# Two-layer trunk: three-branch attention, then multi-window pooling, each with gated FFN

A Trainium2 kernel in Tile, and a series of changes to it. Each change is traced through the code, then its result is given.

The kernel streams every weight outside `small` as blocks of up to 1024 columns through `wraw` on the SyncEngine's DMA queue. `emit_split` copies most blocks into `whi` with ScalarE and puts the remainder into `wlo` with VectorE, while `ahead` keeps three split blocks and five loads in advance. `gemm` multiplies those blocks by activations held as a first half and a remainder half, accumulating 128 by 256 results in the two PSUM slots of the tag `acc`. The attention stage opens `first` for setup and then `hp` and `psA` for the 32 heads; the feed-forward and pooling stages follow in their own pools. Tile generates the semaphores from the accesses to each tile, and a slot is reused only after the earlier tile's accessors are done.

## The inputs

The reference program's inputs, by name, type and shape:

~~~text
x: float32 [1, 256, 2048]
norm_mix: float32 [2, 2048]
norm_ffn: float32 [2, 2048]
norm_final: float32 [2048]
rel_bias: float32 [32, 32]
nsa_w_in: float32 [1, 2048, 5088]
nsa_pos_k: float32 [1, 32, 96]
nsa_pos_v: float32 [1, 32, 64]
nsa_ck_w1: float32 [1, 3072, 256]
nsa_ck_b1: float32 [1, 256]
nsa_ck_w2: float32 [1, 256, 96]
nsa_cv_w1: float32 [1, 2048, 256]
nsa_cv_b1: float32 [1, 256]
nsa_cv_w2: float32 [1, 256, 64]
nsa_w_out: float32 [1, 2048, 2048]
pool_w_in: float32 [1, 2048, 2048]
pool_w_grp: float32 [1, 4, 512, 512]
pool_scale: float32 [1, 2048]
pool_w_out: float32 [1, 2048, 2048]
ffn_w_gu: float32 [2, 2048, 11264]
ffn_w_down: float32 [2, 5632, 2048]
~~~

## The kernel

This version passes the check below.

~~~python
import math
from contextlib import ExitStack
import numpy as np
import concourse.bass as bass
import concourse.tile as tile
from concourse import mybir
from concourse.masks import make_identity
F32 = mybir.dt.float32
F32R = mybir.dt.float32r
AF = mybir.ActivationFunctionType
OP = mybir.AluOpType
AX = mybir.AxisListType
P = 128
D = 2048
S = 256
KC = D // P
NH = 32
G = 4
HG = NH // G
DK = 96
DV = 64
CB = 32
CS = 16
CH = 256
NC = S // CS - 1
DFF = 5632
FT = DFF // P
EPS = 1e-6
NEG = -1e30
WINDOWS = (2, 4, 8, 16)
BLK = 1024
VG = 304
QT = NH // 4 * 3
VPAD = (2 * G + 1) * DV
_c = 0
COLS = {}
for _n, _w in (
    ("g_mix0", KC), ("g_mix1", KC), ("g_ffn0", KC), ("g_ffn1", KC), ("g_fin", KC), ("scale", KC),
    ("b1k", 2), ("b1v", 2), ("posk", CB), ("posv", CB // 2), ("w2k", 2 * DK), ("w2v", 2 * DV),
    ("valid", 2 * CS), ("tbl", NH), ("onehot", S),
):
    COLS[_n] = (_c, _c + _w)
    _c += _w
NSMALL = _c
def nsa_pool_trunk(ctx, tc, xT, small, invcnt, w_qk, w_vg, w1k, w1v, w_o, p_in, p_grp, p_out,
                   gu, down, out):
    nc = tc.nc
    ctx.enter_context(nc.allow_non_contiguous_dma(reason="overlapping rows of the bias"))
    cst = ctx.enter_context(tc.tile_pool(name="cst", bufs=1))
    wp = ctx.enter_context(tc.tile_pool(name="wp", bufs=3))
    xgp = ctx.enter_context(tc.tile_pool(name="xgp", bufs=1))
    tmp = ctx.enter_context(tc.tile_pool(name="tmp", bufs=2))
    mm = ctx.enter_context(tc.tile_pool(name="mm", bufs=2, space=bass.MemoryType.PSUM))
    RAW, SPL = 5, 3
    stream = []
    for j in range(11):
        for b in range(2):
            stream.append(("split", w_qk[j, :, b * BLK:(b + 1) * BLK], P, BLK))
    for b in range(8):
        stream.append(("raw", w1k[:, b * BLK:(b + 1) * BLK], DK, BLK))
    for b in range(4):
        stream.append(("raw", w1v[:, b * BLK:(b + 1) * BLK], P, BLK))
    VB = (3, 3, 3, 3, 2, 2)
    for e in range(2):
        k0 = 0
        for n in VB:
            stream.append(("split", w_vg[e, :, k0 * VG:(k0 + n) * VG], P, n * VG))
            k0 += n
    def tiles(w, n, sizes):
        for j in range(n):
            k0 = 0
            for s in sizes:
                stream.append(("split", w[j, :, k0 * P:(k0 + s) * P], P, s * P))
                k0 += s
    tiles(w_qk[11:], QT, (8, 8))
    tiles(w_o, KC, (8, 8))
    DB = (8, 8, 8, 8, 6, 6)
    tiles(gu[0], 2 * FT, (8, 8))
    tiles(down[0], KC, DB)
    for j in range(4):
        if j:
            for b in range(2):
                stream.append(("split", p_grp[j - 1, :, b * BLK:(b + 1) * BLK], P, BLK))
        tiles(p_in[4 * j:4 * j + 4], 4, (8, 8))
    for b in range(2):
        stream.append(("split", p_grp[3, :, b * BLK:(b + 1) * BLK], P, BLK))
    tiles(p_out, KC, (8, 8))
    tiles(gu[1], 2 * FT, (8, 8))
    tiles(down[1], KC, DB)
    raws, parts = {}, {}
    state = {"dma": 0, "split": 0, "used": 0}
    def emit_dma(b):
        kind, src, p, n = stream[b]
        t = wp.tile([P, BLK], F32, name="wraw", bufs=RAW)
        nc.sync.dma_start(t[:p, :n], src)
        raws[b] = t
    def emit_split(b):
        kind, src, p, n = stream[b]
        if kind == "raw":
            return
        t = raws.pop(b)
        hi = wp.tile([P, BLK], F32, name="whi", bufs=SPL)
        lo = wp.tile([P, BLK], F32, name="wlo", bufs=SPL)
        nc.scalar.activation(hi[:, :n], t[:, :n], AF.Copy)
        nc.vector.tensor_tensor(lo[:, :n], t[:, :n], hi[:, :n].bitcast(F32), op=OP.subtract)
        parts[b] = (hi, lo)
    def ahead(b):
        while state["split"] < min(len(stream), b + SPL):
            while state["dma"] <= state["split"]:
                emit_dma(state["dma"])
                state["dma"] += 1
            emit_split(state["split"])
            state["split"] += 1
        while state["dma"] < min(len(stream), b + RAW):
            emit_dma(state["dma"])
            state["dma"] += 1
    def next_block():
        b = state["used"]
        ahead(b)
        state["used"] += 1
        return raws.pop(b) if stream[b][0] == "raw" else parts.pop(b)
    def product(ps, hi, lo, x, first, last, cols=S):
        nc.tensor.matmul(ps, hi, x[:, 0:cols], start=first, stop=last)
    def gemm(rhs, sizes=(8, 8)):
        ps = mm.tile([P, 512], F32, name="acc")[:, :S]
        k, n = 0, sum(sizes)
        for s in sizes:
            hi, lo = next_block()
            for i in range(s):
                product(ps, hi[:, i * P:(i + 1) * P], lo[:, i * P:(i + 1) * P], rhs[k],
                        k == 0, k == n - 1)
                k += 1
        return ps
    sm = cst.tile([P, NSMALL], F32, name="sm")
    nc.scalar.dma_start(sm, small)
    def col(name, i=None, p=P):
        a, b = COLS[name]
        return sm[:p, a:b] if i is None else sm[:p, a + i:a + i + 1]
    ident = cst.tile([P, P], F32, name="ident")
    make_identity(nc, ident)
    ones = cst.tile([P, P], F32, name="ones")
    nc.vector.memset(ones, 1.0)
    xg = [xgp.tile([P, 2 * S], F32, name=f"xg{c}") for c in range(KC)]
    rst = xgp.tile([P, S], F32, name="rst")
    def rsqrt_of(y, ps, n, tag):
        a = tmp.tile([P, n], F32, name="na" + tag, bufs=1)
        t = tmp.tile([P, n], F32, name="nt" + tag, bufs=1)
        nc.vector.tensor_scalar(a, ps, 1.0 / D, EPS, op0=OP.mult, op1=OP.add)
        nc.vector.reciprocal(t, a)
        nc.scalar.activation(y, t, AF.Sqrt)
        nc.vector.tensor_tensor(t, y, y, op=OP.mult)
        nc.vector.tensor_tensor(t, t, a, op=OP.mult)
        nc.vector.tensor_scalar(t, t, -0.5, 1.5, op0=OP.mult, op1=OP.add)
        nc.vector.tensor_tensor(y, y, t, op=OP.mult)
    def spread(c, x, gain):
        nc.scalar.activation(xg[c][:, :S], x, AF.Copy, scale=col(gain, c))
        nc.vector.scalar_tensor_tensor(xg[c][:, S:], x, col(gain, c), xg[c][:, :S].bitcast(F32),
                                       op0=OP.mult, op1=OP.subtract)
    def squares(c, x, acc):
        sq = tmp.tile([P, S], F32, name="sq")
        if c == 0:
            nc.gpsimd.tensor_tensor(acc, x, x, op=OP.mult)
        else:
            nc.gpsimd.tensor_tensor(sq, x, x, op=OP.mult)
            nc.gpsimd.tensor_tensor(acc, acc, sq, op=OP.add)
    def row_factors(acc):
        ps = mm.tile([P, 512], F32, name="acc")[:, :S]
        nc.tensor.matmul(ps, ones, acc, start=True, stop=True)
        rsqrt_of(rst, ps, S, "r")
    op = ctx.enter_context(ExitStack())
    o_pool = op.enter_context(tc.tile_pool(name="o_pool", bufs=1, side="right"))
    oT = [o_pool.tile([P, 2 * S], F32, name=f"oT{c}") for c in range(KC)]
    at = ctx.enter_context(ExitStack())
    ap = at.enter_context(tc.tile_pool(name="ap", bufs=1, reuse_waits="tile"))
    kt = {a: ap.tile([DK, G, 528], F32R, name=f"kt{a}") for a in "hl"}
    v0 = {a: ap.tile([P, 2, VPAD], F32R, name=f"v0{a}") for a in "hl"}
    v1 = ap.tile([P, 2, VPAD], F32, name="v1")
    vc = ap.tile([NC, VPAD], F32, name="vc")
    gates = ap.tile([P, NH, 6], F32, name="gates")
    rcol = ap.tile([P, 2], F32, name="rcol")
    rstq = ap.tile([P, S], F32, name="rstq")
    for t in (kt["h"], kt["l"], v0["h"], v0["l"], v1, vc):
        nc.gpsimd.memset(t.bitcast(F32) if t.dtype == F32R else t, 0.0)
    with tc.tile_pool(name="first", bufs=1, reuse_waits="tile") as fp:
        acc = fp.tile([P, 4, S], F32, name="acc0")
        for q in range(4):
            x4 = fp.tile([P, 4, S], F32, name="x4", bufs=2)
            nc.scalar.dma_start(x4, xT[q * 512:(q + 1) * 512, :].rearrange("(c p) t -> p c t", p=P))
            if q == 0:
                ahead(0)
            for c in range(4):
                spread(4 * q + c, x4[:, c, :], "g_mix0")
            if q == 0:
                nc.scalar.activation(acc, x4, AF.Square)
            else:
                s4 = fp.tile([P, 4, S], F32, name="s4")
                nc.scalar.activation(s4, x4, AF.Square)
                nc.vector.tensor_tensor(acc, acc, s4, op=OP.add)
        nc.vector.tensor_tensor(acc[:, 0:2], acc[:, 0:2], acc[:, 2:4], op=OP.add)
        nc.vector.tensor_tensor(acc[:, 0], acc[:, 0], acc[:, 1], op=OP.add)
        row_factors(acc[:, 0])
        nc.vector.tensor_scalar(rstq, rst, DK ** -0.5, None, op0=OP.mult)
        pc = mm.tile([P, 512], F32, name="acc")[:, :2]
        for t in range(2):
            nc.tensor.matmul(pc[:, t:t + 1], acc[:, 0, t * P:(t + 1) * P], ones[:, 0:1], start=True,
                             stop=True)
        rsqrt_of(rcol, pc, 2, "c")
        pr = mm.tile([P, 512], F32, name="acc")[:NH, :S]
        nc.tensor.matmul(pr, col("tbl", p=NH), col("onehot", p=NH), start=True, stop=True)
        rrow = fp.tile([NH, 512], F32, name="rrow")
        nc.vector.memset(rrow[:, S:], NEG)
        nc.vector.tensor_copy(rrow[:, :S], pr)
        skew = tc.dram_tile([P, NH, 512], F32, name="skew")
        nc.scalar.dma_start(skew.rearrange("i h v -> h i v"),
                            rrow[:, None, :].to_broadcast([NH, P, 512]))
        kc = fp.tile([DK, G, S], F32, name="kc")
        def heads(ps, j, dst, fac):
            nc.vector.tensor_tensor(dst[:, j, :], ps[:DK], fac[:DK], op=OP.mult)
            nc.vector.tensor_tensor(dst[32 * j:32 * j + 32, 3, :], ps[DK:], fac[DK:], op=OP.mult)
        for j in range(3):
            heads(gemm(xg), j, kc, rst)
        vcT = fp.tile([P, CS // 2, G, CS], F32, name="vcT")
        for j in range(2):
            ps = gemm(xg).rearrange("p (c i k) -> p i c k", i=CS // 2, k=2)
            f = rst.rearrange("p (c i k) -> p i c k", i=CS // 2, k=2)
            for g in range(2):
                a = slice(g * DV, (g + 1) * DV)
                for k in range(2):
                    nc.vector.tensor_tensor(vcT[k * DV:(k + 1) * DV, :, 2 * j + g, :],
                                            ps[a, :, :, k], f[a, :, :, k], op=OP.mult)
        kab, vab = [], []
        for u in range(2):
            t = fp.tile([DK, CS, G * CS], F32, name=f"kab{u}")
            w = col("posk", p=DK)[:, u * CS:(u + 1) * CS]
            for g in range(G):
                nc.gpsimd.tensor_tensor(t[:, :, g * CS:(g + 1) * CS],
                                        kc[:, g, :].rearrange("d (c j) -> d j c", j=CS),
                                        w[:, :, None].to_broadcast([DK, CS, CS]), op=OP.add)
            kab.append(t)
            t = fp.tile([P, CS // 2, G * CS], F32, name=f"vab{u}")
            w = col("posv")[:, u * CS // 2:(u + 1) * CS // 2]
            nc.gpsimd.tensor_tensor(t, vcT.rearrange("p i g c -> p i (g c)"),
                                    w[:, :, None].to_broadcast([P, CS // 2, G * CS]), op=OP.add)
            vab.append(t)
        for br in range(2):
            kf = fp.tile([DK, G, S], F32, name="kf", bufs=2)
            for j in range(3):
                heads(gemm(xg), j, kf, rst)
            src = kf.rearrange("d g (u s) -> d g u s", u=2)
            for u in range(2):
                dst = {a: kt[a][:, :, CS + u * S + br * P:CS + u * S + br * P + P] for a in "hl"}
                nc.scalar.activation(dst["h"], src[:, :, u], AF.Copy)
                nc.vector.tensor_tensor(dst["l"], src[:, :, u], dst["h"].bitcast(F32), op=OP.subtract)
        def hidden(ab, nj, p, bias, tag):
            ps = [mm.tile([P, 512], F32, name="acc")[:, :G * NC] for _ in range(2)]
            for j in range(nj):
                if j % 4 == 0:
                    w = next_block()
                u, i = divmod(j, nj // 2)
                x = ab[u].rearrange("p i (g c) -> p i g c", g=G)[:, i, :, u:u + NC]
                for h in range(2):
                    o = (j % 4) * CH + h * P
                    nc.tensor.matmul(ps[h], w[:p, o:o + P], x, start=j == 0, stop=j == nj - 1)
            hid = fp.tile([P, 2, G * NC], F32, name="hid" + tag)
            for h in range(2):
                nc.scalar.activation(hid[:, h], ps[h], AF.Gelu_apprx_tanh, bias=col(bias, h))
            return hid
        hk = hidden(kab, CB, DK, "b1k", "k")
        pk = mm.tile([P, 512], F32, name="acc")[:DK, :G * NC]
        w2 = col("w2k").rearrange("p (h d) -> p h d", h=2)
        for h in range(2):
            nc.tensor.matmul(pk, w2[:, h], hk[:, h], start=h == 0, stop=h == 1)
        src = pk.rearrange("d (g n) -> d g n", g=G)
        nc.scalar.activation(kt["h"][:, :, :NC], src, AF.Copy)
        nc.vector.tensor_tensor(kt["l"][:, :, :NC], src, kt["h"][:, :, :NC].bitcast(F32),
                                op=OP.subtract)
        hv = hidden(vab, CB // 2, P, "b1v", "v")
        pv = mm.tile([P, 512], F32, name="acc")[:NC, :G * DV]
        w2 = col("w2v").rearrange("p (h d) -> p h d", h=2)
        for g in range(G):
            for h in range(2):
                nc.tensor.matmul(pv[:, g * DV:(g + 1) * DV], hv[:, h, g * NC:(g + 1) * NC], w2[:, h],
                                 start=h == 0, stop=h == 1)
        def values(t):
            return t[:, DV:].rearrange("p (g z d) -> p g z d", g=G, z=2)[:, :, 0, :]
        nc.scalar.activation(values(vc), pv.rearrange("n (g d) -> n g d", g=G), AF.Copy)
        for br in range(2):
            ps = [mm.tile([P, 512], F32, name="acc")[:, :VG] for _ in range(2)]
            k = 0
            for n in VB:
                hi, lo = next_block()
                for i in range(n):
                    w = [a[:, i * VG:(i + 1) * VG] for a in (hi, lo)]
                    for t in range(2):
                        x = [xg[k][:, a * S + t * P:a * S + t * P + P] for a in range(2)]
                        nc.tensor.matmul(ps[t], x[0], w[0], start=k == 0, stop=k == KC - 1)
                    k += 1
            src = [p[:, :G * DV].rearrange("s (g d) -> s g d", g=G) for p in ps]
            h0, l0 = (values(v0[a][:, br]) for a in "hl")
            nc.scalar.activation(h0, src[0], AF.Copy, scale=rcol[:, 0:1])
            for g in range(G):
                nc.vector.scalar_tensor_tensor(l0[:, g], src[0][:, g], rcol[:, 0:1],
                                               h0[:, g].bitcast(F32), op0=OP.mult, op1=OP.subtract)
            nc.scalar.activation(values(v1[:, br]), src[1], AF.Copy, scale=rcol[:, 1:2])
            for t in range(2):
                places = ((0, 32, 0, 4 + 1 - t), (32, 48, 0, 2 - 2 * t)) if br == 0 else (
                    (0, 16, 16, 2 - 2 * t), (16, 48, 0, 3 - 2 * t))
                for a, b, h, k in places:
                    nc.scalar.activation(gates[:, h:h + b - a, k], ps[t][:, G * DV + a:G * DV + b],
                                         AF.Sigmoid, scale=rcol[:, t:t + 1])
    hp = at.enter_context(tc.tile_pool(name="hp", bufs=2, reuse_waits="tile"))
    psA = at.enter_context(tc.tile_pool(name="psA", bufs=1, space=bass.MemoryType.PSUM))
    bias = {}
    def load_bias(h):
        bias[h] = hp.tile([P, 384], F32, name="bias", bufs=3)
        nc.sync.dma_start(bias[h], bass.AP(tensor=skew.tensor, offset=skew.offset + h * 512 + 127,
                                           ap=[[NH * 512 - 1, P], [1, 384]]))
    def view(t, off, dims):
        return bass.AP(tensor=t.tensor, offset=t.offset + off, ap=[list(t.ap[0])] + dims)
    def scores(h, qh, ql):
        g, a = h // HG, h % 4
        ps = psA.tile([P, 3, 512], F32, name="ps_s")
        for bank, tok, c0, n in ((0, P, 0, 272), (1, P, 272, S), (2, 0, 0, 272)):
            q = [t[:, a, tok:tok + P] for t in (qh, ql)]
            k = [kt[t][:, g, c0:c0 + n] for t in "hl"]
            o = ps[:, bank, :n]
            nc.tensor.matmul(o, q[0], k[0], start=True, stop=False)
            nc.tensor.matmul(o, q[0], k[1], start=False, stop=False)
            nc.tensor.matmul(o, q[1], k[0], start=False, stop=True)
        b = bias.pop(h)
        if h + 3 < NH:
            load_bias(h + 3)
        p = hp.tile([P, 800], F32, name="prob", bufs=3)
        nc.vector.tensor_tensor(view(p, 0, [[S, 2], [P, 2], [1, P]]),
                                view(ps, CS, [[P, 2], [512 - CS, 2], [1, P]]),
                                view(b, 0, [[0, 2], [P, 2], [1, P]]), op=OP.add)
        nc.vector.tensor_tensor(view(p, 512, [[P, 2], [1, P]]),
                                view(ps, 1024 + CS, [[P, 2], [1, P]]),
                                view(b, P, [[0, 2], [1, P]]), op=OP.add)
        nc.vector.tensor_tensor(view(p, 768, [[CS, 2], [1, NC]]),
                                view(ps, 0, [[1024, 2], [1, NC]]),
                                view(b, CB - 1, [[P, 2], [CS, NC]]), op=OP.add)
        mx = hp.tile([P, 6], F32, name="mx")
        su = hp.tile([P, 6], F32, name="su")
        nc.vector.tensor_reduce(mx[:, 0:2], view(p, 0, [[S, 2], [1, S]]), axis=AX.X, op=OP.max,
                                negate=True)
        nc.vector.tensor_reduce(mx[:, 2:4], view(p, 512, [[P, 2], [1, P]]), axis=AX.X, op=OP.max,
                                negate=True)
        nc.vector.tensor_reduce(mx[:, 4:6], view(p, 768, [[CS, 2], [1, NC]]), axis=AX.X, op=OP.max,
                                negate=True)
        pieces = ((0, S), (S, S), (512, P), (640, P), (768, NC), (768 + CS, NC))
        for i, (o, n) in enumerate(pieces):
            nc.scalar.activation(p[:, o:o + n], p[:, o:o + n], AF.Exp, bias=mx[:, i:i + 1],
                                 accum_out=su[:, i:i + 1])
        nc.vector.reciprocal(su, su)
        nc.vector.tensor_tensor(su, su, gates[:, h, :], op=OP.mult)
        for i, (o, n) in enumerate(pieces[:4]):
            nc.vector.tensor_scalar(p[:, o:o + n], p[:, o:o + n], su[:, i:i + 1], None, op0=OP.mult)
        for i, (o, n) in list(enumerate(pieces))[4:]:
            m = col("valid")[:, (i - 4) * CS:(i - 4) * CS + NC]
            nc.vector.scalar_tensor_tensor(p[:, o:o + n], p[:, o:o + n], su[:, i:i + 1], m,
                                           op0=OP.mult, op1=OP.mult)
        return p
    def turned(p):
        ps = psA.tile([P, 1024], F32, name="ps_t")
        for i, o in enumerate((512, 0, 640, S, P, S + P)):
            nc.tensor.transpose(ps[:, i * P:(i + 1) * P], p[:, o:o + P], ident)
        for i, o in enumerate((768 + CS, 768)):
            nc.tensor.transpose(ps[:NC, 768 + i * P:768 + (i + 1) * P], p[:, o:o + NC], ident)
        th = hp.tile([P, 512], F32R, name="th", bufs=3)
        tl = hp.tile([P, 512], F32R, name="tl", bufs=3)
        t1 = hp.tile([P, S], F32, name="t1", bufs=3)
        tcm = hp.tile([NC, S], F32, name="tcm", bufs=3)
        nc.scalar.activation(th, ps[:, :512], AF.Copy)
        nc.vector.tensor_tensor(tl, ps[:, :512], th.bitcast(F32), op=OP.subtract)
        nc.scalar.activation(t1, ps[:, 512:768], AF.Copy)
        nc.vector.tensor_copy(tcm, ps[:NC, 768:])
        return th, tl, t1, tcm
    def outputs(h, po, th, tl, t1, tcm):
        g, odd = h // HG, h % 2
        c = DV * (2 * g + 1 - odd)
        for br in range(2):
            va, vb, vd = (t[:, br, c:c + P] for t in (v0["h"], v0["l"], v1))
            xa, xb = th[:, br * S:(br + 1) * S], tl[:, br * S:(br + 1) * S]
            nc.tensor.matmul(po, va, xa, start=not odd and br == 0, stop=False)
            nc.tensor.matmul(po, va, xb, start=False, stop=False)
            nc.tensor.matmul(po, vb, xa, start=False, stop=False)
            nc.tensor.matmul(po[:, P:], vd, t1[:, br * P:(br + 1) * P], start=False, stop=False)
        nc.tensor.matmul(po, vc[:, c:c + P], tcm, start=False, stop=bool(odd))
    for h in range(3):
        load_bias(h)
    for q in range(NH // 4):
        qf = hp.tile([DK, 4, S], F32, name="qf", bufs=1)
        for j in range(3):
            heads(gemm(xg), j, qf, rstq)
        qh = hp.tile([DK, 4, S], F32R, name="qh")
        ql = hp.tile([DK, 4, S], F32R, name="ql")
        nc.scalar.activation(qh, qf, AF.Copy)
        nc.vector.tensor_tensor(ql, qf, qh.bitcast(F32), op=OP.subtract)
        for h in range(4 * q, 4 * q + 4):
            t = turned(scores(h, qh, ql))
            if h % 2 == 0:
                po = psA.tile([P, 512], F32, name="ps_o")[:, :S]
            outputs(h, po, *t)
            if h % 2:
                o = oT[h // 2]
                nc.scalar.activation(o[:, :S], po, AF.Copy)
                nc.vector.tensor_tensor(o[:, S:], po, o[:, :S].bitcast(F32), op=OP.subtract)
    at.close()
    xp = ctx.enter_context(tc.tile_pool(name="xp", bufs=1, reuse_waits="tile"))
    x = [xp.tile([P, S], F32, name=f"x{c}") for c in range(KC)]
    acc = xp.tile([P, S], F32, name="acc1")
    for c in range(KC):
        nc.sync.dma_start(x[c], xT[c * P:(c + 1) * P, :])
    def add_to_x(c, ps, gain):
        nc.vector.tensor_tensor(x[c], ps, x[c], op=OP.add)
        if gain:
            spread(c, x[c], gain)
        squares(c, x[c], acc)
    def ffn(gain, fpool):
        hid = [fpool.tile([P, 2 * S], F32, name=f"hid{f}") for f in range(FT)]
        for f in range(FT):
            pg = gemm(xg)
            pu = gemm(xg)
            a = tmp.tile([P, S], F32, name="gate")
            b = tmp.tile([P, S], F32, name="up")
            nc.vector.tensor_tensor(a, pg, rst, op=OP.mult)
            nc.scalar.activation(a, a, AF.Silu)
            nc.vector.tensor_tensor(b, pu, rst, op=OP.mult)
            nc.gpsimd.tensor_tensor(b, a, b, op=OP.mult)
            nc.scalar.activation(hid[f][:, :S], b, AF.Copy)
            nc.vector.tensor_tensor(hid[f][:, S:], b, hid[f][:, :S].bitcast(F32), op=OP.subtract)
        for c in range(KC):
            add_to_x(c, gemm(hid, DB), gain)
    for c in range(KC):
        add_to_x(c, gemm(oT), "g_ffn0")
    op.close()
    row_factors(acc)
    with tc.tile_pool(name="f0", bufs=1, reuse_waits="tile") as fpool:
        ffn("g_mix1", fpool)
    row_factors(acc)
    with tc.tile_pool(name="pl", bufs=1, reuse_waits="tile") as pl:
        icnt = pl.tile([P, 4, S], F32, name="icnt")
        nc.sync.dma_start(icnt, invcnt)
        pooled = [pl.tile([P, 2 * S], F32, name=f"pooled{c}") for c in range(KC)]
        mixed = [pl.tile([P, 2 * S], F32, name=f"mixed{c}") for c in range(KC)]
        us = [pl.tile([P, CS + S], F32, name=f"u{i}") for i in range(3)]
        for u in us:
            nc.gpsimd.memset(u[:, :CS], 0.0)
        def pool_chunk(c):
            g = c // 4
            ps = gemm(xg)
            u = us[c % 3]
            nc.vector.tensor_tensor(u[:, CS:], ps, rst, op=OP.mult)
            src, n = u, 1
            while n < WINDOWS[g]:
                t = pl.tile([P, CS + S], F32, name=f"sum{n}", bufs=2)
                lo = CS - (WINDOWS[g] - 2 * n)
                nc.gpsimd.tensor_tensor(t[:, lo:], src[:, lo:], src[:, lo - n:CS + S - n], op=OP.add)
                src, n = t, 2 * n
            m = pl.tile([P, S], F32, name="mean", bufs=2)
            nc.gpsimd.tensor_tensor(m, src[:, CS:], icnt[:, g], op=OP.mult)
            nc.gpsimd.tensor_tensor(m, m, u[:, CS:], op=OP.subtract)
            nc.scalar.activation(pooled[c][:, :S], m, AF.Copy)
            nc.vector.tensor_tensor(pooled[c][:, S:], m, pooled[c][:, :S].bitcast(F32),
                                    op=OP.subtract)
        def mix_group(g):
            for b in range(2):
                hi, lo = next_block()
                for j in range(2):
                    c = 4 * g + 2 * b + j
                    ps = mm.tile([P, 512], F32, name="acc")[:, :S]
                    for k in range(4):
                        o = (4 * j + k) * P
                        product(ps, hi[:, o:o + P], lo[:, o:o + P], pooled[4 * g + k], k == 0, k == 3)
                    nc.scalar.activation(mixed[c][:, :S], ps, AF.Copy, scale=col("scale", c))
                    nc.vector.scalar_tensor_tensor(mixed[c][:, S:], ps, col("scale", c),
                                                   mixed[c][:, :S].bitcast(F32), op0=OP.mult,
                                                   op1=OP.subtract)
        for g in range(4):
            if g:
                mix_group(g - 1)
            for c in range(4 * g, 4 * g + 4):
                pool_chunk(c)
        mix_group(3)
        for c in range(KC):
            add_to_x(c, gemm(mixed), "g_ffn1")
    row_factors(acc)
    with tc.tile_pool(name="f1", bufs=1, reuse_waits="tile") as fpool:
        ffn(None, fpool)
    row_factors(acc)
    with tc.tile_pool(name="last", bufs=1, reuse_waits="tile") as lp:
        for q in range(4):
            o = lp.tile([P, 4, S], F32, name=f"o{q}")
            for c in range(4):
                k = 4 * q + c
                nc.vector.scalar_tensor_tensor(o[:, c], x[k], col("g_fin", k), rst, op0=OP.mult,
                                               op1=OP.mult)
            nc.sync.dma_start(out[q * 512:(q + 1) * 512, :].rearrange("(c p) t -> p c t", p=P), o)
def _buckets():
    n = np.arange(S)
    big = 16 + (np.log(np.maximum(n, 1).astype(np.float32) / np.float32(16))
                / np.float32(math.log(8.0)) * np.float32(16)).astype(np.int32)
    return np.where(n < 16, n, np.minimum(big, 31))
def _lay_out(i):
    f = np.float32
    def block(w):
        k, n = w.shape
        return np.ascontiguousarray(
            w.reshape(k // P, P, n // P, P).transpose(2, 1, 0, 3).reshape(n // P, P, -1))
    def fours(w, width=DK):
        cols = []
        for q in range(w.shape[1] // (4 * width)):
            for j in range(3):
                cols.append(np.arange((4 * q + j) * width, (4 * q + j + 1) * width))
                cols.append((4 * q + 3) * width + np.arange(32 * j, 32 * j + 32))
        return w[:, np.concatenate(cols)]
    w = np.asarray(i["nsa_w_in"])[0]
    at = np.cumsum([0, NH * DK, G * DK, G * DV, G * DK, G * DV, G * DK, G * DV, 3 * NH])
    q, kc, vc, ks, vs, kw, vw, g = (w[:, a:b] for a, b in zip(at[:-1], at[1:]))
    a = {}
    a["w_qk"] = block(np.concatenate([fours(kc), vc, fours(ks), fours(kw), fours(q)], axis=1))
    vg = np.stack([np.concatenate([vs, g[:, :48]], 1), np.concatenate([vw, g[:, 48:]], 1)])
    a["w_vg"] = np.ascontiguousarray(
        vg.reshape(2, KC, P, VG).transpose(0, 2, 1, 3).reshape(2, P, KC * VG))
    a["w1k"] = np.ascontiguousarray(
        np.asarray(i["nsa_ck_w1"])[0].reshape(CB, DK, CH).transpose(1, 0, 2).reshape(DK, -1))
    a["w1v"] = np.ascontiguousarray(
        np.asarray(i["nsa_cv_w1"])[0].reshape(CB // 2, P, CH).transpose(1, 0, 2).reshape(P, -1))
    a["w_o"] = block(np.asarray(i["nsa_w_out"])[0])
    a["p_in"] = block(np.asarray(i["pool_w_in"])[0])
    a["p_out"] = block(np.asarray(i["pool_w_out"])[0])
    grp = np.asarray(i["pool_w_grp"])[0]
    a["p_grp"] = np.stack([block(x).transpose(1, 0, 2).reshape(P, -1) for x in grp])
    gu = np.asarray(i["ffn_w_gu"])
    a["gu"] = np.stack([
        np.stack([block(x[:, :DFF]), block(x[:, DFF:])], 1).reshape(2 * FT, P, -1) for x in gu])
    a["down"] = np.stack([block(x) for x in np.asarray(i["ffn_w_down"])])
    a["xT"] = np.ascontiguousarray(np.asarray(i["x"])[0].T)
    sm = np.zeros((P, NSMALL), f)
    def put(name, v):
        lo, hi = COLS[name]
        sm[:v.shape[0], lo:hi] = v
    def cols(v):
        return np.asarray(v).reshape(-1, P).T
    for k in range(2):
        put(f"g_mix{k}", cols(i["norm_mix"][k]))
        put(f"g_ffn{k}", cols(i["norm_ffn"][k]))
    put("g_fin", cols(i["norm_final"]))
    put("scale", cols(i["pool_scale"][0]))
    put("b1k", cols(i["nsa_ck_b1"][0]))
    put("b1v", cols(i["nsa_cv_b1"][0]))
    put("posk", np.asarray(i["nsa_pos_k"])[0].T)
    put("posv", np.asarray(i["nsa_pos_v"])[0].reshape(CB // 2, P).T)
    put("w2k", np.asarray(i["nsa_ck_w2"])[0].reshape(2, P, DK).transpose(1, 0, 2).reshape(P, -1))
    put("w2v", np.asarray(i["nsa_cv_w2"])[0].reshape(2, P, DV).transpose(1, 0, 2).reshape(P, -1))
    put("tbl", np.asarray(i["rel_bias"]))
    ends = np.arange(NC) * CS + CB - 1
    valid = np.zeros((P, 2, CS), f)
    for t in range(2):
        valid[:, 1 - t, :NC] = (t * P + np.arange(P))[:, None] >= ends
    put("valid", valid.reshape(P, -1))
    put("onehot", (_buckets()[::-1][None, :] == np.arange(NH)[:, None]).astype(f))
    a["small"] = sm
    cnt = np.stack([np.minimum(np.arange(S) + 1, n) for n in WINDOWS]).astype(f)
    a["invcnt"] = np.ascontiguousarray(np.broadcast_to((f(1) / cnt)[None], (P, 4, S)))
    return a
_INS = ["xT", "small", "invcnt", "w_qk", "w_vg", "w1k", "w1v", "w_o", "p_in", "p_grp", "p_out", "gu",
        "down"]
def kernel(**inputs):
    import concourse.bacc as _bacc
    from concourse.bass_utils import run_bass_kernel_spmd as _run
    laid = _lay_out(inputs)
    nc = _bacc.Bacc("TRN2", target_bir_lowering=False, num_devices=1)
    arrays, args = {}, []
    for name in _INS:
        a = np.ascontiguousarray(laid[name])
        arrays[f"in_{name}"] = a
        args.append(nc.dram_tensor(f"in_{name}", a.shape, mybir.dt.from_np(a.dtype),
                                   kind="ExternalInput").ap())
    out = nc.dram_tensor("out_T", (D, S), F32, kind="ExternalOutput").ap()
    with tile.TileContext(nc) as tc, ExitStack() as ctx:
        nsa_pool_trunk(ctx, tc, *args, out)
    r = _run(nc, [arrays], core_ids=[0])
    return np.ascontiguousarray(np.asarray(r.results[0]["out_T"]).T).reshape(1, S, D)
~~~

## The check

Each version is built for the chip and then run in the instruction-level simulator with its race detector on. The run must end, and the outputs must be finite and agree with the reference within bounds. A version can fail by a data race (a PSUM bank conflict among them), a semaphore race, a deadlock, NaN or inf, wrong values, a read of memory that it has not written, or a refusal by the build. The simulator fills memory that was never written with NaN and refuses most reads of bytes that still belong to an earlier tile. Tile gives a tile its slot at its first write; tiles of one tag take their slots in the order in which the code first writes them, while other ready work may be reordered; a deadlock over slots is found when the kernel is built.

## Change 1, to the kernel above

~~~diff
--- before.py
+++ after.py
@@ -99,8 +99,8 @@
         if kind == "raw":
             return
         t = raws.pop(b)
-        hi = wp.tile([P, BLK], F32, name="whi", bufs=SPL)
-        lo = wp.tile([P, BLK], F32, name="wlo", bufs=SPL)
+        hi = wp.tile([P, BLK], F32R, name="whi", bufs=SPL)
+        lo = wp.tile([P, BLK], F32R, name="wlo", bufs=SPL)
         nc.scalar.activation(hi[:, :n], t[:, :n], AF.Copy)
         nc.vector.tensor_tensor(lo[:, :n], t[:, :n], hi[:, :n].bitcast(F32), op=OP.subtract)
         parts[b] = (hi, lo)
@@ -120,7 +120,9 @@
         state["used"] += 1
         return raws.pop(b) if stream[b][0] == "raw" else parts.pop(b)
     def product(ps, hi, lo, x, first, last, cols=S):
-        nc.tensor.matmul(ps, hi, x[:, 0:cols], start=first, stop=last)
+        nc.tensor.matmul(ps, hi, x[:, 0:cols], start=first, stop=False)
+        nc.tensor.matmul(ps, hi, x[:, cols:2 * cols], start=False, stop=False)
+        nc.tensor.matmul(ps, lo, x[:, 0:cols], start=False, stop=last)
     def gemm(rhs, sizes=(8, 8)):
         ps = mm.tile([P, 512], F32, name="acc")[:, :S]
         k, n = 0, sum(sizes)
@@ -140,11 +142,11 @@
     make_identity(nc, ident)
     ones = cst.tile([P, P], F32, name="ones")
     nc.vector.memset(ones, 1.0)
-    xg = [xgp.tile([P, 2 * S], F32, name=f"xg{c}") for c in range(KC)]
+    xg = [xgp.tile([P, 2 * S], F32R, name=f"xg{c}") for c in range(KC)]
     rst = xgp.tile([P, S], F32, name="rst")
     def rsqrt_of(y, ps, n, tag):
-        a = tmp.tile([P, n], F32, name="na" + tag, bufs=1)
-        t = tmp.tile([P, n], F32, name="nt" + tag, bufs=1)
+        a = tmp.tile([P, S], F32, name="na" + tag, bufs=1)[:, :n]
+        t = tmp.tile([P, S], F32, name="nt" + tag, bufs=1)[:, :n]
         nc.vector.tensor_scalar(a, ps, 1.0 / D, EPS, op0=OP.mult, op1=OP.add)
         nc.vector.reciprocal(t, a)
         nc.scalar.activation(y, t, AF.Sqrt)
@@ -169,7 +171,7 @@
         rsqrt_of(rst, ps, S, "r")
     op = ctx.enter_context(ExitStack())
     o_pool = op.enter_context(tc.tile_pool(name="o_pool", bufs=1, side="right"))
-    oT = [o_pool.tile([P, 2 * S], F32, name=f"oT{c}") for c in range(KC)]
+    oT = [o_pool.tile([P, 2 * S], F32R, name=f"oT{c}") for c in range(KC)]
     at = ctx.enter_context(ExitStack())
     ap = at.enter_context(tc.tile_pool(name="ap", bufs=1, reuse_waits="tile"))
     kt = {a: ap.tile([DK, G, 528], F32R, name=f"kt{a}") for a in "hl"}
@@ -184,7 +186,7 @@
     with tc.tile_pool(name="first", bufs=1, reuse_waits="tile") as fp:
         acc = fp.tile([P, 4, S], F32, name="acc0")
         for q in range(4):
-            x4 = fp.tile([P, 4, S], F32, name="x4", bufs=2)
+            x4 = fp.tile([P, 4, S], F32, name="x4", bufs=4)
             nc.scalar.dma_start(x4, xT[q * 512:(q + 1) * 512, :].rearrange("(c p) t -> p c t", p=P))
             if q == 0:
                 ahead(0)
@@ -193,7 +195,7 @@
             if q == 0:
                 nc.scalar.activation(acc, x4, AF.Square)
             else:
-                s4 = fp.tile([P, 4, S], F32, name="s4")
+                s4 = fp.tile([P, 4, S], F32, name="s4", bufs=2)
                 nc.scalar.activation(s4, x4, AF.Square)
                 nc.vector.tensor_tensor(acc, acc, s4, op=OP.add)
         nc.vector.tensor_tensor(acc[:, 0:2], acc[:, 0:2], acc[:, 2:4], op=OP.add)
@@ -293,7 +295,9 @@
                     w = [a[:, i * VG:(i + 1) * VG] for a in (hi, lo)]
                     for t in range(2):
                         x = [xg[k][:, a * S + t * P:a * S + t * P + P] for a in range(2)]
-                        nc.tensor.matmul(ps[t], x[0], w[0], start=k == 0, stop=k == KC - 1)
+                        nc.tensor.matmul(ps[t], x[0], w[0], start=k == 0, stop=False)
+                        nc.tensor.matmul(ps[t], x[0], w[1], start=False, stop=False)
+                        nc.tensor.matmul(ps[t], x[1], w[0], start=False, stop=k == KC - 1)
                     k += 1
             src = [p[:, :G * DV].rearrange("s (g d) -> s g d", g=G) for p in ps]
             h0, l0 = (values(v0[a][:, br]) for a in "hl")
@@ -418,7 +422,7 @@
             spread(c, x[c], gain)
         squares(c, x[c], acc)
     def ffn(gain, fpool):
-        hid = [fpool.tile([P, 2 * S], F32, name=f"hid{f}") for f in range(FT)]
+        hid = [fpool.tile([P, 2 * S], F32R, name=f"hid{f}") for f in range(FT)]
         for f in range(FT):
             pg = gemm(xg)
             pu = gemm(xg)
@@ -442,8 +446,8 @@
     with tc.tile_pool(name="pl", bufs=1, reuse_waits="tile") as pl:
         icnt = pl.tile([P, 4, S], F32, name="icnt")
         nc.sync.dma_start(icnt, invcnt)
-        pooled = [pl.tile([P, 2 * S], F32, name=f"pooled{c}") for c in range(KC)]
-        mixed = [pl.tile([P, 2 * S], F32, name=f"mixed{c}") for c in range(KC)]
+        pooled = [pl.tile([P, 2 * S], F32R, name=f"pooled{c}") for c in range(KC)]
+        mixed = [pl.tile([P, 2 * S], F32R, name=f"mixed{c}") for c in range(KC)]
         us = [pl.tile([P, CS + S], F32, name=f"u{i}") for i in range(3)]
         for u in us:
             nc.gpsimd.memset(u[:, :CS], 0.0)
~~~

The change declares `whi`, `wlo`, `xg`, `oT`, `hid`, `pooled` and `mixed` as F32R, expands `product` and the `w_vg` loop to three matmuls, widens the `rsqrt_of` tiles, and adds `x4` and `s4` buffers. Two things are to be checked: whether the pools open beside `first` still fit in SBUF, and whether both operands of every matmul on the retyped tiles agree in dtype.

Before `first` opens, six SBUF pools are open, and an F32R element takes 4 bytes like an F32 one. Per partition, with tiles padded to 32 bytes, `cst` takes 4.1 KiB, `wp` (5 + 3 + 3) × 4 = 44, `xgp` 33, `o_pool` 32 and `ap` 34. `tmp` takes 10, since `"na" + tag` and `"nt" + tag` are now 1 KiB for both tags. Together that is 157.1 KiB.

`first` needs `acc0` 4, four `x4` 16, two `s4` 8, `rrow` 2, `kc` 4, `vcT` 2, `kab` 8, `vab` 4, `kf` 8 and the two `hid` tiles 0.9: 56.9 KiB. The Trainium skill (SBUF — State Buffer) gives about 208 KiB usable, which leaves 50.9, so `first` cannot be placed. `hp`, at 52 KiB, would not fit either, but it opens after `first` has closed.

The matmuls agree: `product` and the `w_vg` loop pair F32R with F32R, and `hidden` pairs F32 `wraw` with F32 `kab` or `vab`. Space alone refuses this build.

Verdict: the build refuses it.

Result: the version was refused by the build.

~~~text
ValueError: Not enough space for pool "first" with 56.9375 kb per partition, max_allocated=0 in MemoryType.SB. There was 50.71875 kb per partition left
  Pool allocated at kernel.py:186
  line 586, in kernel: with tile.TileContext(nc) as tc, ExitStack() as ctx:
~~~

## Change 2, to the kernel above

~~~diff
--- before.py
+++ after.py
@@ -120,7 +120,9 @@
         state["used"] += 1
         return raws.pop(b) if stream[b][0] == "raw" else parts.pop(b)
     def product(ps, hi, lo, x, first, last, cols=S):
-        nc.tensor.matmul(ps, hi, x[:, 0:cols], start=first, stop=last)
+        nc.tensor.matmul(ps, hi, x[:, 0:cols], start=first, stop=False)
+        nc.tensor.matmul(ps, hi, x[:, cols:2 * cols], start=False, stop=False)
+        nc.tensor.matmul(ps, lo, x[:, 0:cols], start=False, stop=last)
     def gemm(rhs, sizes=(8, 8)):
         ps = mm.tile([P, 512], F32, name="acc")[:, :S]
         k, n = 0, sum(sizes)
~~~

The change makes `product` issue three matmuls into `ps`, adding `hi` with the second half of `x` and `lo` with the first half. Two things are to be checked: whether every `wlo` tile and every second half passed as `x` is written before these matmuls read it, and whether `start` is set only on the first matmul of each accumulation in `ps`.

`emit_split` writes `lo[:, :n]` for every split block, and `gemm` reads `s` slices of 128 columns where `n` is `s * P`; `mix_group` reads up to column 1024 of a 1024-column block. The second halves have writers too: `spread` fills `xg[c][:, S:]`, the odd heads fill all 16 `oT`, and `ffn`, `pool_chunk` and `mix_group` fill `hid`, `pooled` and `mixed`. Each write comes earlier in the code, and Tile orders the matmul behind it. `ahead(b)` splits up to block b+2, which takes the slot of block b-1, or of an older block across the raw ones, whose matmuls are all written by then, so the three `wlo` slots close no circle.

`start=first` stands on the first of the three matmuls, and the other two carry `start=False`. By the Trainium skill (PSUM — Partial Sum Buffer), a matmul without the flag adds where the bit is set. All three write the same 256 columns of one 2 KiB bank, and `pg` and `pu` hold different banks. Every operand is F32, and the added terms carry only the remainders of the split.

Verdict: it passes the check.

Result: the version passed the check.

## Change 3, on top of change 2

This one passes the check and is taken as given; some later changes start from it.

~~~diff
--- before.py
+++ after.py
@@ -99,8 +99,8 @@
         if kind == "raw":
             return
         t = raws.pop(b)
-        hi = wp.tile([P, BLK], F32, name="whi", bufs=SPL)
-        lo = wp.tile([P, BLK], F32, name="wlo", bufs=SPL)
+        hi = wp.tile([P, BLK], F32R, name="whi", bufs=SPL)
+        lo = wp.tile([P, BLK], F32R, name="wlo", bufs=SPL)
         nc.scalar.activation(hi[:, :n], t[:, :n], AF.Copy)
         nc.vector.tensor_tensor(lo[:, :n], t[:, :n], hi[:, :n].bitcast(F32), op=OP.subtract)
         parts[b] = (hi, lo)
@@ -142,7 +142,7 @@
     make_identity(nc, ident)
     ones = cst.tile([P, P], F32, name="ones")
     nc.vector.memset(ones, 1.0)
-    xg = [xgp.tile([P, 2 * S], F32, name=f"xg{c}") for c in range(KC)]
+    xg = [xgp.tile([P, 2 * S], F32R, name=f"xg{c}") for c in range(KC)]
     rst = xgp.tile([P, S], F32, name="rst")
     def rsqrt_of(y, ps, n, tag):
         a = tmp.tile([P, n], F32, name="na" + tag, bufs=1)
@@ -171,7 +171,7 @@
         rsqrt_of(rst, ps, S, "r")
     op = ctx.enter_context(ExitStack())
     o_pool = op.enter_context(tc.tile_pool(name="o_pool", bufs=1, side="right"))
-    oT = [o_pool.tile([P, 2 * S], F32, name=f"oT{c}") for c in range(KC)]
+    oT = [o_pool.tile([P, 2 * S], F32R, name=f"oT{c}") for c in range(KC)]
     at = ctx.enter_context(ExitStack())
     ap = at.enter_context(tc.tile_pool(name="ap", bufs=1, reuse_waits="tile"))
     kt = {a: ap.tile([DK, G, 528], F32R, name=f"kt{a}") for a in "hl"}
@@ -420,7 +420,7 @@
             spread(c, x[c], gain)
         squares(c, x[c], acc)
     def ffn(gain, fpool):
-        hid = [fpool.tile([P, 2 * S], F32, name=f"hid{f}") for f in range(FT)]
+        hid = [fpool.tile([P, 2 * S], F32R, name=f"hid{f}") for f in range(FT)]
         for f in range(FT):
             pg = gemm(xg)
             pu = gemm(xg)
@@ -444,8 +444,8 @@
     with tc.tile_pool(name="pl", bufs=1, reuse_waits="tile") as pl:
         icnt = pl.tile([P, 4, S], F32, name="icnt")
         nc.sync.dma_start(icnt, invcnt)
-        pooled = [pl.tile([P, 2 * S], F32, name=f"pooled{c}") for c in range(KC)]
-        mixed = [pl.tile([P, 2 * S], F32, name=f"mixed{c}") for c in range(KC)]
+        pooled = [pl.tile([P, 2 * S], F32R, name=f"pooled{c}") for c in range(KC)]
+        mixed = [pl.tile([P, 2 * S], F32R, name=f"mixed{c}") for c in range(KC)]
         us = [pl.tile([P, CS + S], F32, name=f"u{i}") for i in range(3)]
         for u in us:
             nc.gpsimd.memset(u[:, :CS], 0.0)
~~~

## Change 4, to the kernel above

~~~diff
--- before.py
+++ after.py
@@ -140,7 +140,7 @@
     make_identity(nc, ident)
     ones = cst.tile([P, P], F32, name="ones")
     nc.vector.memset(ones, 1.0)
-    xg = [xgp.tile([P, 2 * S], F32, name=f"xg{c}") for c in range(KC)]
+    xg = [xgp.tile([P, 2 * S], F32R, name=f"xg{c}") for c in range(KC)]
     rst = xgp.tile([P, S], F32, name="rst")
     def rsqrt_of(y, ps, n, tag):
         a = tmp.tile([P, n], F32, name="na" + tag, bufs=1)
~~~

The change declares the `xg` tiles as F32R and leaves `whi`, `wlo` and the other tiles as they were. Two things are to be checked: whether the matmuls in `product` and the `w_vg` loop may pair an F32 `hi` with an F32R `xg`, and whether results stay within bounds when only the first half of `xg` is read.

`emit_split` makes `whi` with `wp.tile([P, BLK], F32, name="whi", bufs=SPL)`, and `product` passes it as the stationary operand. The moving operand is `x[:, 0:cols]`, a slice of an `xg` tile that is now F32R, with no `.bitcast(F32)` on it. A matmul with a float32 or float32r operand must have both operands in that one dtype; `scores` pairs F32R `qh` with F32R `kt`, and `outputs` pairs F32 `v1` with F32 `t1`.

The earlier matmuls, `ones` with `acc` and `tbl` with `onehot`, are F32 on both sides. Then `heads(gemm(xg), j, kc, rst)` at `j` = 0 calls `product` with F32 `hi` and F32R `xg[0]`, and the build refuses that matmul. The `w_vg` loop holds the same mismatch with the roles exchanged, F32R `x[0]` and F32 `w[0]`, but it is written later.

`spread` puts the rounded product into columns 0 to 255 and the remainder into 256 to 511, and `product` reads only the former. No value is ever computed, so the bounds do not come into play.

Verdict: the build refuses it.

Result: the version was refused by the build.

~~~text
AssertionError: matmul: lhsT has dtype dt.float32 and rhs dt.float32r; when either input is float32 or float32r both must have the same dtype (the compiler back end fails NEFF generation with NCC_IBIR034 "Mixing of 32-bit and non-32-bit Matmult inputs not supported"); tensor_copy one operand into a tile of the other's dtype
  line 583, in kernel: nsa_pool_trunk(ctx, tc, *args, out)
  line 221, in nsa_pool_trunk: heads(gemm(xg), j, kc, rst)
  line 130, in gemm: product(ps, hi[:, i * P:(i + 1) * P], lo[:, i * P:(i + 1) * P], rhs[k],
  line 123, in product: nc.tensor.matmul(ps, hi, x[:, 0:cols], start=first, stop=last)
~~~

## Change 5, on top of change 3

~~~diff
--- before.py
+++ after.py
@@ -195,7 +195,7 @@
             if q == 0:
                 nc.scalar.activation(acc, x4, AF.Square)
             else:
-                s4 = fp.tile([P, 4, S], F32, name="s4")
+                s4 = fp.tile([P, 4, S], F32, name="s4", bufs=2)
                 nc.scalar.activation(s4, x4, AF.Square)
                 nc.vector.tensor_tensor(acc, acc, s4, op=OP.add)
         nc.vector.tensor_tensor(acc[:, 0:2], acc[:, 0:2], acc[:, 2:4], op=OP.add)
@@ -295,7 +295,9 @@
                     w = [a[:, i * VG:(i + 1) * VG] for a in (hi, lo)]
                     for t in range(2):
                         x = [xg[k][:, a * S + t * P:a * S + t * P + P] for a in range(2)]
-                        nc.tensor.matmul(ps[t], x[0], w[0], start=k == 0, stop=k == KC - 1)
+                        nc.tensor.matmul(ps[t], x[0], w[0], start=k == 0, stop=False)
+                        nc.tensor.matmul(ps[t], x[0], w[1], start=False, stop=False)
+                        nc.tensor.matmul(ps[t], x[1], w[0], start=False, stop=k == KC - 1)
                     k += 1
             src = [p[:, :G * DV].rearrange("s (g d) -> s g d", g=G) for p in ps]
             h0, l0 = (values(v0[a][:, br]) for a in "hl")
~~~

The change gives `s4` two buffers and has the `w_vg` loop accumulate three matmuls per `k` and `t`, adding the `w[1]` and `x[1]` terms. Two things are to be checked: whether `first` with the second `s4` slot still fits in SBUF beside the open pools, and whether `ps[0]` and `ps[1]` each accumulate undisturbed while their matmuls interleave.

F32R and F32 both take 4 bytes. Per partition the pools open beside `first` are `cst` 4.1 KiB, `wp` 44, `xgp` 33, `tmp` 8.1, `o_pool` 32 and `ap` 34, together 155.2. `first` holds `acc0` 4, two `x4` 8, two `s4` 8, `rrow` 2, `kc` 4, `vcT` 2, `kab` 8, `vab` 4, `kf` 8 and the two `hid` tiles 0.9, together 48.9. The sum is 204.1 KiB, below the roughly 208 KiB usable that the Trainium skill (SBUF — State Buffer) states, so the second `s4` slot fits.

`ps[0]` and `ps[1]` are two `acc` tiles of `[P, 512]` F32, one 2 KiB bank each. For each `t`, `k` runs 0 to 15 and issues 48 matmuls, of which only the first at `k == 0` has `start` set. That flag clears bits in its own bank alone, so alternating `t` disturbs neither sum. Both operands are F32R, `w[1]` reads at most 912 columns that `emit_split` wrote, and `x[1]` reads the half that `spread` wrote. The added terms restore remainders.

Verdict: it passes the check.

Result: the version passed the check.

## Change 6, on top of change 3

~~~diff
--- before.py
+++ after.py
@@ -99,8 +99,8 @@
         if kind == "raw":
             return
         t = raws.pop(b)
-        hi = wp.tile([P, BLK], F32R, name="whi", bufs=SPL)
-        lo = wp.tile([P, BLK], F32R, name="wlo", bufs=SPL)
+        hi = wp.tile([P, BLK], F32, name="whi", bufs=SPL)
+        lo = wp.tile([P, BLK], F32, name="wlo", bufs=SPL)
         nc.scalar.activation(hi[:, :n], t[:, :n], AF.Copy)
         nc.vector.tensor_tensor(lo[:, :n], t[:, :n], hi[:, :n].bitcast(F32), op=OP.subtract)
         parts[b] = (hi, lo)
@@ -295,7 +295,9 @@
                     w = [a[:, i * VG:(i + 1) * VG] for a in (hi, lo)]
                     for t in range(2):
                         x = [xg[k][:, a * S + t * P:a * S + t * P + P] for a in range(2)]
-                        nc.tensor.matmul(ps[t], x[0], w[0], start=k == 0, stop=k == KC - 1)
+                        nc.tensor.matmul(ps[t], x[0], w[0], start=k == 0, stop=False)
+                        nc.tensor.matmul(ps[t], x[0], w[1], start=False, stop=False)
+                        nc.tensor.matmul(ps[t], x[1], w[0], start=False, stop=k == KC - 1)
                     k += 1
             src = [p[:, :G * DV].rearrange("s (g d) -> s g d", g=G) for p in ps]
             h0, l0 = (values(v0[a][:, br]) for a in "hl")
~~~

The change returns `whi` and `wlo` to F32, with `xg` still F32R, and has the `w_vg` loop accumulate three matmuls per `k` and `t`. Two things are to be checked: whether the added terms accumulate into `ps[t]` with `start` set only at the first matmul, and whether a matmul may take `hi` or `lo` with the dtype that its other operand has.

In the `w_vg` loop `k` runs 0 to 15, because `VB` sums to 16, and each `t` issues three matmuls per `k`. Only the first carries `start=k == 0`; the next two carry `start=False`, and `stop` is set on the third at `k == KC - 1`. `ps[0]` and `ps[1]` are separate `[P, 512]` F32 tiles, one 2 KiB bank each, so the accumulation as written is in order.

`whi` and `wlo` are now `F32` tiles, while `xg` in the version it starts from is `F32R`. A matmul with a float32 or float32r operand needs both operands in that same dtype. `row_factors`, `pc` and `pr` come first and are F32 on both sides. Next, `heads(gemm(xg), j, kc, rst)` reaches `product` at `k` = 0, where `nc.tensor.matmul(ps, hi, x[:, 0:cols], start=first, stop=False)` takes F32 `hi` and F32R `xg[0]`. The build refuses there. The `w_vg` matmuls, and the later products with `oT`, `hid`, `pooled` and `mixed`, mix the same two dtypes but are written after it.

Verdict: the build refuses it.

Result: the version was refused by the build.

~~~text
AssertionError: matmul: lhsT has dtype dt.float32 and rhs dt.float32r; when either input is float32 or float32r both must have the same dtype (the compiler back end fails NEFF generation with NCC_IBIR034 "Mixing of 32-bit and non-32-bit Matmult inputs not supported"); tensor_copy one operand into a tile of the other's dtype
  line 587, in kernel: nsa_pool_trunk(ctx, tc, *args, out)
  line 223, in nsa_pool_trunk: heads(gemm(xg), j, kc, rst)
  line 132, in gemm: product(ps, hi[:, i * P:(i + 1) * P], lo[:, i * P:(i + 1) * P], rhs[k],
  line 123, in product: nc.tensor.matmul(ps, hi, x[:, 0:cols], start=first, stop=False)
~~~

## Change 7, to the kernel above

~~~diff
--- before.py
+++ after.py
@@ -293,7 +293,9 @@
                     w = [a[:, i * VG:(i + 1) * VG] for a in (hi, lo)]
                     for t in range(2):
                         x = [xg[k][:, a * S + t * P:a * S + t * P + P] for a in range(2)]
-                        nc.tensor.matmul(ps[t], x[0], w[0], start=k == 0, stop=k == KC - 1)
+                        nc.tensor.matmul(ps[t], x[0], w[0], start=k == 0, stop=False)
+                        nc.tensor.matmul(ps[t], x[0], w[1], start=False, stop=False)
+                        nc.tensor.matmul(ps[t], x[1], w[0], start=False, stop=k == KC - 1)
                     k += 1
             src = [p[:, :G * DV].rearrange("s (g d) -> s g d", g=G) for p in ps]
             h0, l0 = (values(v0[a][:, br]) for a in "hl")
~~~

The change has the `w_vg` loop issue three matmuls per `k` and `t` into `ps[t]`, adding `x[0]` with `w[1]` and `x[1]` with `w[0]`. Two things are to be checked: whether the slices of `lo` and the second halves of `xg` that are now read have been written, and whether the interleaved groups in `ps[0]` and `ps[1]` leave each other's partial sums intact.

A `w_vg` block has `n * VG` columns, 912 for `n` = 3 and 608 for `n` = 2, and `emit_split` writes `lo[:, :n]` over exactly that width. The loop reads `i * VG` to `(i + 1) * VG` with `i` below the block's count, so `w[1]` stays inside it. `x[1]` reads columns `S + t * P` to `S + t * P + P` of `xg[k]`; `spread` wrote columns 256 to 511 of all 16 tiles during the four `x4` steps. Tile tracks both writes and holds the matmuls behind them. A `wlo` slot passes on only after the accesses to its old tile are done, and the matmuls of a block are already written when the block three later is split.

`ps[0]` and `ps[1]` occupy the two `acc` slots, each `[P, 512]` F32, which is one 2 KiB bank. A `start` matmul clears bits in its own bank only. Each bank gets one, at `k == 0`, and 47 matmuls that add to the same 304 columns. Operands are F32 throughout, so the dtypes agree, and the new terms add only the remainders of the two splits.

Verdict: it passes the check.

Result: the version passed the check.
